# A change to a kernel

A Trainium2 kernel in raw Bass. Each change is traced through the code before it is run; then its result is given, and at the end why.

## The inputs

From the reference program:

~~~python
D_MODEL = 1024
BATCH = 1
SEQ = 256
DEPTH = 2
DEC_BATCH = 8
DEC_SEQ = 1
PAST_LEN = 2048
PAGE_SIZE = 128
N_MIXERS = 2
N_LRU_LAYERS = (DEPTH + 1) // 2
N_MLSTM_LAYERS = DEPTH // 2
CONV_W = 4
D_RNN = D_MODEL
LRU_BLOCKS = 16
LRU_BW = D_RNN // LRU_BLOCKS
LRU_C = 8.0
M_INNER = 2 * D_MODEL
M_HEADS = 4
M_HD = M_INNER // M_HEADS
QKV_BS = 4
M_CHUNK = 64
N_KEYS = 128
N_EXPERTS = N_KEYS * N_KEYS
P_HEADS = 8
P_DKEY = 256
P_HALF = P_DKEY // 2
P_TOPK = 16
PEER_BLOCK = 256
EPS = 1e-6
kernel_name = 'hybrid_rglru_mlstm_peer_adaln_step'
~~~

The reference program's inputs, by name, type and shape:

~~~text
x_prompt: float32 [1, 256, 1024]
x_sample: float32 [8, 1, 1024]
c_prompt: float32 [1, 1024]
c_sample: float32 [8, 1024]
state_lru_h: float32 [1, 8, 1024]
state_lru_conv: float32 [1, 8, 3, 1024]
state_mlstm_C: float32 [1, 8, 4, 512, 512]
state_mlstm_n: float32 [1, 8, 4, 512]
state_mlstm_m: float32 [1, 8, 4]
state_mlstm_conv: float32 [1, 8, 3, 2048]
w_ada: float32 [2, 1024, 6144]
b_ada: float32 [2, 6144]
norm_mix: float32 [2, 1024]
norm_ffn: float32 [2, 1024]
norm_f: float32 [1024]
lru_w_in: float32 [1, 1024, 2048]
lru_conv_w: float32 [1, 4, 1024]
lru_conv_b: float32 [1, 1024]
lru_w_a: float32 [1, 16, 64, 64]
lru_b_a: float32 [1, 1024]
lru_w_i: float32 [1, 16, 64, 64]
lru_b_i: float32 [1, 1024]
lru_lambda: float32 [1, 1024]
lru_w_out: float32 [1, 1024, 1024]
ml_w_in: float32 [1, 1024, 4096]
ml_conv_w: float32 [1, 4, 2048]
ml_conv_b: float32 [1, 2048]
ml_w_q: float32 [1, 512, 4, 4]
ml_w_k: float32 [1, 512, 4, 4]
ml_w_v: float32 [1, 512, 4, 4]
ml_w_ig: float32 [1, 6144, 4]
ml_b_ig: float32 [1, 4]
ml_w_fg: float32 [1, 6144, 4]
ml_b_fg: float32 [1, 4]
ml_skip: float32 [1, 2048]
ml_ln_g: float32 [1, 2048]
ml_w_out: float32 [1, 2048, 1024]
peer_w_q: float32 [2, 1024, 2048]
peer_keys: float32 [2, 8, 2, 128, 128]
peer_u: float32 [2, 16384, 1024]
peer_v: float32 [2, 16384, 1024]
~~~

## The kernel

This version passes the check below. Parts that the changes do not touch are left out, as marked.

~~~python
from contextlib import ExitStack
import concourse.bass as bass
from concourse import mybir
ALU = mybir.AluOpType
ACT = mybir.ActivationFunctionType
F32 = mybir.dt.float32
F32R = mybir.dt.float32r
U32 = mybir.dt.uint32
AX_X = mybir.AxisListType.X
P = 128
TILE = 1024
SLOTS = 8
HALVES = 4
PAIRS = SLOTS // 2
BANK = 512
LRU_C = 8.0
EPS = 1e-6
# ... lines 18 to 20 left out
MIXED = (72, 120)
# ... lines 22 to 52 left out
def decoder_step(nc, stream, cols_d, consts_d, c_d, x_d, lru_h_d, lru_conv_d, ml_conv_d, ml_n_d, gates_d, C_d,
                 y_o, lru_h_o, lru_conv_p_o, lru_conv_s_o, ml_conv_p_o, ml_conv_s_o, n_p_o, n_s_o, m_o,
                 C_p_o, C_s_o):
    NC, TOK = x_d.shape[1], x_d.shape[2]
    NSMP = lru_conv_d.shape[3]
    NPR = TOK - NSMP
    KM = ml_conv_d.shape[1]
    D, M_INNER = NC * P, KM * P
    HEADS = 4
    HC = KM // HEADS
    MHD = M_INNER // HEADS
    NSEQ = NSMP + 1
    KEYS = P
# ... lines 66 to 68 left out
    FIRST, NTILES = tile_plan(D, D, M_INNER, 2, KEYS)
    HALF = half_plan(D, D, M_INNER, KEYS)
# ... lines 71 to 73 left out
    with ExitStack() as ctx:
        def sb(name, shape, dt=F32):
            return ctx.enter_context(nc.sbuf_tensor(name, shape, dt))
        def sem(name):
            return ctx.enter_context(nc.semaphore(name))
# ... lines 79 to 89 left out
        ident, iota, ones = (consts[:, i * P:(i + 1) * P] for i in range(3))
        causal = consts[:, 3 * P:4 * P]
        lam8 = sb("lam8", [P, NC])
        v_pick = sb("v_pick", [2 * NSMP, NSMP], F32R)
# ... lines 94 to 104 left out
        w_hi, w_lo = w_parts[:, 0], w_parts[:, 1]
        g_hi, g_lo = g_parts[:, 0], g_parts[:, 1]
        ps = ctx.enter_context(nc.psum_tensor("ps", [P, 8, BANK], F32))
# ... lines 108 to 127 left out
        def col(name, i=0, n=1):
            return cols[:, COL[name][0] + i:COL[name][0] + i + n]
# ... lines 130 to 148 left out
        hT = vT
# ... lines 150 to 159 left out
        GB = RB + M_INNER
# ... lines 161 to 183 left out
        hsq = scr(2048, KM, NPR)
        hstd = big(GB + 384, HEADS, NPR)
# ... lines 186 to 192 left out
        S = big(TB + 16 * TOK, NB, 16, KEYS)
# ... lines 194 to 268 left out
        cp_copied = sem("cp_copied")
        cp_stored = sem("cp_stored")
        sbc_done = sem("sbc_done")
        sqn_ready = sem("sqn_ready")
        sden_done = sem("sden_done")
        C_in = [sem(f"C_in{i}") for i in range(CBUFS)]
# ... lines 275 to 281 stand in the diff
        qs_ready = sem("qs_ready")
        C_scaled = sem("C_scaled")
        C_new = sem("C_new")
        rd_scaled = sem("rd_scaled")
        rd_ready = sem("rd_ready")
        rd_summed = sem("rd_summed")
        hn_ready = sem("hn_ready")
# ... lines 289 to 295 left out
        mu_done = sem("mu_done")
        hc_ready = sem("hc_ready")
        hsq_ready = sem("hsq_ready")
        var_done = sem("var_done")
        hvar_ready = sem("hvar_ready")
        hstd_ready = sem("hstd_ready")
        z_ready = sem("z_ready")
# ... lines 303 to 320 left out
        hi_ready = sem("hi_ready")
        lo_ready = [sem("lo_even_ready"), sem("lo_odd_ready")]
# ... lines 323 to 328 left out
        def mixed(l, row):
            return l == 0 and MIXED[0] <= row < MIXED[1]
        def u_tile_at(l, row):
            if mixed(l, row):
                k = 2 * (row - MIXED[0])
                return FIRST["u0_ada1"] + k, HALF["u0_ada1"] + 2 * k
            name, k = ("u0_end", row - MIXED[1]) if l == 0 and row >= MIXED[1] else (f"u{l}", row)
            return FIRST[name] + k, HALF[name] + 2 * k
        def half_of(n, half):
# ... lines 338 to 345 stand in the diff
        block = ctx.enter_context(nc.Block())
        GROUPS = TOK // 4
        VS_AT = 4 * (KM // 4)
        N_STORES = 10
        @block.sync
        def _(sp):
# ... lines 352 to 356 left out
            def rounds_of_pairs(first, end):
                with sp.Fori(first, end) as r:
# ... lines 359 to 365 left out
            def half_C(C, u):
                return C[u // 2][:, u % 2 * 2 * MHD:(u % 2 + 1) * 2 * MHD]
            def flat(v):
                return v.rearrange("p a b -> p (a b)")
            def load_C(u):
                sp.dma_start(flat(Cbuf[u % CBUFS]), half_C(C_d, u)).then_inc(C_in[u % CBUFS], 16)
            rounds = NTILES // 2 // PAIRS
            z0 = FIRST["ml_z"] // 2
# ... lines 374 to 381 left out
            for u in range(UNITS):
                sp.wait_ge(C_new, u + 1)
                sp.dma_start(half_C(C_s_o, u), flat(Cbuf[u % CBUFS])).then_inc(C_out[u % CBUFS], 16)
# ... lines 385 to 398 left out
            rounds_of_pairs(again, rounds)
            pairs(rounds * PAIRS, NTILES // 2)
        @block.tensor
        def _(pe):
            def need(n0, k, r=0):
                pe.wait_ge(pair_in[(n0 + k) // 2 % PAIRS], (r + (n0 + k) // SLOTS + 1) * 16)
            def w_at(n0, k, c):
                return ring[:, (n0 + k) % SLOTS, c * P:(c + 1) * P]
            def begins(ins, n0, k):
                if (n0 + k) % 2 == 0:
# ... lines 409 to 418 stand in the diff
                        if v_row is None:
                            x_hi, x_lo = h_hi[:, c, :], h_lo[:, c, :]
                            first, end = start and c == 0, stop and c == NC - 1
                        else:
                            x_hi, x_lo = g_hi[:, v_row % 2, :], g_lo[:, v_row % 2, :]
                            out, first, end = ps[:, c, 0:TOK], start, stop
                        if norm is not None:
                            pe.wait_ge(h_ready, norm * NC + c + 1)
                        last = mm(out, w[0], x_hi, first, False)
                        if c == 0:
                            begins(last, n, 0)
                        mm(out, w[0], x_lo, False, False)
                        last = mm(out, w[1], x_hi, False, end)
                    last.then_inc(half_used, 1)
            def norm_sum(n):
                for c in range(NC):
                    pe.wait_ge(squares_done, n * NC + c + 1)
                    last = mm(ps[:, 0, 0:TOK], ones, sq[:, c, :], c == 0, c == NC - 1)
                last.then_inc(ssq_done, 1)
            def residual_out(name, rhs, KC, chunk_ready=None):
                per = KC // NC
                for m in range(NC):
                    for t in range(per):
                        k = m * per + t
                        need(FIRST[name], k)
                        for c in range(NC):
                            if m == 0 and chunk_ready:
                                pe.wait_ge(chunk_ready, c + 1)
                            last = mm(ps[:, m, 0:TOK], w_at(FIRST[name], k, c), rhs[:, t * NC + c, :],
                                      t == 0 and c == 0, t == per - 1 and c == NC - 1)
                            if c == 0:
                                begins(last, FIRST[name], k)
                last.then_inc(out_done, 1)
            def ada_tile(n, c, j0, rounds=0):
                for half in range(2):
                    j = j0 + half
                    pe.wait_ge(lo_ready[half], rounds * SLOTS + (j // 2 + 1))
# ... lines 456 to 461 left out
            def ada_part(l, copied, at):
                for half in range(2):
                    pe.wait_ge(ada_copied, copied + (half + 1))
# ... lines 465 to 476 left out
            for k in range(2 * NC):
                if k >= 4:
                    pe.wait_ge((lin_x, lin_y)[k % 2], (k - 4) // 2 + 1)
                split_chunk(ps[:, k % 4, 0:TOK], n0 + 3 * k, HALF["lru_in"] + 6 * k,
                            norm=0 if k == 0 else None)
                if k > 0 and 2 * k % NC == 0:
                    part = 1 + 2 * k // NC
# ... lines 484 to 492 left out
            for g in range(2):
                for c in range(NC):
# ... lines 495 to 497 left out
                    if n == 0:
                        begins(mm(ps[:, 0, NPR:TOK], w_at(n0, 0, 0), xr[:, 0, NPR:TOK]), n0, 0)
                        last = mm(ps[:, 0, 0:NPR], w_at(n0, 0, 0), xr[:, 0, 0:NPR])
                    else:
                        last = mm(ps[:, n % 6, 0:TOK], w_at(n0, g, c), xr[:, c, :])
# ... lines 503 to 505 left out
            def peer(l):
                norm_sum(2 * l + 1)
                n0 = FIRST[f"wq{l}"]
                for k in range(2 * PH):
                    if k >= 4:
                        pe.wait_ge(pq_ready[l], k - 3)
                    split_chunk(ps[:, k % 4, 0:TOK], n0 + k, HALF[f"wq{l}"] + 2 * k,
                                norm=2 * l + 1 if k == 0 else None)
                n0 = FIRST[f"keys{l}"]
# ... lines 515 to 517 left out
                for b, (t0, nb) in enumerate(BLOCKS):
                    for q in range(4):
                        if n >= 4:
                            pe.wait_ge(sc_ready[l], n - 3)
                        for i in range(4):
                            k = 4 * q + i
                            last = mm(ps[0:nb, 4 + n % 4, i * P:(i + 1) * P], pq[:, k, t0:t0 + nb],
                                      w_at(n0, k // 8, k % 8))
                            if n == 0 and i == 0:
# ... lines 527 to 533 stand in the diff
                        mix = mixed(l, row)
                        if l == 0 and row == MIXED[1] + 1:
                            ada_part(1, 2 * 11, 5 * NC * NSEQ).then_inc(ada_done, 1)
# ... lines 537 to 551 stand in the diff
                    with pe.Fori(1, 6) as r:
                        u_rows(r, MIXED[0])
                    u_rows(0, MIXED[1])
                for b, (t0, nb) in enumerate(BLOCKS):
                    pe.wait_ge(picks_ready[l], b + 1)
                    for i in range(3):
                        last = nc.tensor.transpose(ps[:, 4 + b, i * P:i * P + nb], picks[0:nb, b, i, :],
                                                   ident[0:nb, 0:nb])
                    last.then_inc(pickT_done[l], 1)
                def route(r, s):
# ... lines 562 to 566 left out
                    for i in range(4):
                        last = mm(ps[:, s, i:BANK:4], oh_j[s][:, i, :], oh_i[s][:, i, :])
                    last.then_inc(route_done[l], 1)
                pe.wait_ge(g_ready[l], KEYS)
                for s in range(OH):
                    route(0, s)
                with pe.Fori(1, GROUPS // OH) as r:
# ... lines 574 to 577 left out
                n0 = FIRST[f"v{l}"]
                pe.wait_ge(routed[l], GROUPS)
                pe.wait_ge(mod_ready, 3)
                def v_rows(r, first=False, end=False):
                    for k in range(SLOTS):
                        pe.wait_ge(g_lo_ready[l], r * SLOTS + (k + 1))
                        split_chunk(None, n0 + k, HALF[f"v{l}"] + 2 * k, r, first and k == 0, end and k == SLOTS - 1, k)
                v_rows(0, first=True)
                with pe.Fori(1, KEYS // SLOTS - 1) as r:
# ... lines 587 to 654 left out
            for hd in range(HEADS):
                pick = ident[0:HEADS, hd:hd + 1].to_broadcast([HEADS, P])
                half = slice(hd % 2 * NPR, (hd % 2 + 1) * NPR)
# ... lines 658 to 677 left out
            for hd in range(HEADS):
                if hd >= 2:
                    pe.wait_ge(num_read, hd - 1)
                for e in range(HC):
                    o = ps[:, hd % 2 * 2 + e // 2, e % 2 * NPR:(e % 2 + 1) * NPR]
                    e0 = (hd * HC + e) * P
                    mm(o, vt[:, 0, e0:e0 + P], Sw[:, hd, 0:NPR])
                    last = mm(o[:, P:NPR], vt[:, 1, e0:e0 + P], Sw[:, hd, NPR:NPR + P], False, True, True)
                last.then_inc(num_done, 1)
            pe.wait_ge(sqn_ready, 1)
            for hd in range(HEADS):
                for c in range(HC):
                    last = mm(ps[:, 7, P + hd * NSMP:P + (hd + 1) * NSMP], ones, qn[:, hd * HC + c, :],
                              c == 0, c == HC - 1)
# ... lines 692 to 696 left out
            def prompt_C(n):
                hd = n // HC
                if n >= 2:
                    pe.wait_ge(cp_copied, n - 1)
                for t in range(2):
                    mm(ps[:, 7, NPR + n:NPR + n + 1], kt[:, t, n * P:(n + 1) * P], ones[:, 0:1], t == 0, t == 1)
                for t in range(2):
                    last = mm(ps[:, 5 + n % 2, :], kt[:, t, n * P:(n + 1) * P],
                              vt[:, t, hd * MHD:(hd + 1) * MHD], t == 0, t == 1)
                last.then_inc(cp_done, 1)
            def spread_v(m):
                b, hd = m // HEADS, m % HEADS
                if m >= 2:
                    pe.wait_ge(C_new, 2 * (m - 2) + 2)
                mm(ps[:, m % 2, :], v_pick[:, b:b + 1].to_broadcast([2 * NSMP, P]),
                   v_stack[:, hd * MHD:(hd + 1) * MHD]).then_inc(vb_done, 1)
            def read_C(m):
                b, hd = m // HEADS, m % HEADS
                at = 2 * HEADS * NSMP // 2 - 1 - (hd * NSMP + b)
# ... lines 716 to 726 stand in the diff
            for m in range(NSMP * HEADS):
                if m + 1 < NSMP * HEADS:
                    spread_v(m + 1)
                if m < KM:
                    if m >= 2:
                        pe.wait_ge(z_ready, m - 1)
                    split_chunk(ps[:, 2 + m % 2, 0:TOK], n0 + m, HALF["ml_z"] + 2 * m)
                if m >= 1:
# ... lines 735 to 747 stand in the diff
                last = nc.tensor.transpose(ps[:, 0, e * HEADS * NSMP:(e + 1) * HEADS * NSMP],
                                           Cq[0:HEADS * NSMP, e * P:(e + 1) * P],
                                           ident[0:HEADS * NSMP, 0:HEADS * NSMP])
# ... lines 751 to 757 stand in the diff
            residual_out("ml_out", hT, KM)
            peer(1)
            norm_sum(4)
        @block.scalar
        def _(act):
            def flat(v):
                return v.rearrange("p c t -> p (c t)")
            def func(to, of, f, **kw_):
                return nc.scalar.activation(to, of, f, **kw_)
            def high(n, j0, rounds=0):
                act.wait_ge(pair_in[n // 2 % PAIRS], (rounds + n // SLOTS + 1) * 16)
                for half in range(2):
                    j = j0 + half
                    if j >= HALVES or not isinstance(rounds, int):
                        act.wait_ge(half_used, rounds * (2 * SLOTS) + (j - HALVES + 1))
                    func(w_hi[:, j % HALVES, :], half_of(n, half), ACT.Copy).then_inc(hi_ready, 1)
            def tile_used(j0, rounds=0):
                act.wait_ge(half_used, rounds * (2 * SLOTS) + (j0 + 2))
# ... lines 776 to 785 left out
            def norm(n, stage=None):
                for c in range(NC):
                    if n > 0:
                        act.wait_ge(x_ready, (n - 1) * NC + c + 1)
                    func(sq[:, c, :], x[:, c, :], ACT.Square).then_inc(squares_done, 1)
                if stage:
                    for t in range(2):
                        high(FIRST[stage] + t, HALF[stage] + 2 * t)
                act.wait_ge(ms_ready, n + 1)
                func(rstd, rstd, ACT.Sqrt).then_inc(rms_ready, 1)
# ... lines 796 to 808 left out
            func(lam8[:], col("lru_lambda", 0, NC), ACT.Abs).then_inc(lam_abs, 1)
# ... lines 810 to 812 left out
            n0, j0 = FIRST["lru_in"], HALF["lru_in"]
# ... lines 814 to 823 left out
            for g, (to, bias) in enumerate(((ra, "lru_b_a"), (ig, "lru_b_i"))):
                for c in range(NC):
                    n = g * NC + c
                    act.wait_ge(lgate_done, n + 1)
                    func(to[:, c, :], ps[:, n % 6, 0:TOK], ACT.Sigmoid, bias=col(bias, c)).then_inc(lgate_act, 1)
            act.wait_ge(loga_ready, 1)
            for hf in HALVES_OF_NC:
                func(flat(ra[:, hf, :]), flat(la[:, hf, :]), ACT.Exp).then_inc(a_ready, 1)
            for i, hf in enumerate(HALVES_OF_NC):
                act.wait_ge(a_ready, i + 1)
                func(flat(la[:, hf, :]), flat(la[:, hf, :]), ACT.Tanh, scale=-1.0).then_inc(a_ready, 1)
            for i, hf in enumerate(HALVES_OF_NC):
                act.wait_ge(tt_ready, i + 1)
                func(flat(la[:, hf, :]), flat(la[:, hf, :]), ACT.Sqrt).then_inc(sqrt_ready, 1)
            def peer(l):
# ... lines 839 to 844 left out
                n0, j0 = FIRST[f"wq{l}"], HALF[f"wq{l}"]
# ... lines 846 to 864 left out
                def rows(r, first_row):
                    for row in range(first_row, first_row + SLOTS):
                        mix = mixed(l, row)
                        rounds = r * 2 if mix else r
# ... lines 869 to 916 left out
                n0, j0 = FIRST[f"v{l}"], HALF[f"v{l}"]
                def v_rows(r):
                    for k in range(SLOTS):
                        high(n0 + k, j0 + 2 * k, r)
                        if not (isinstance(r, int) and k < 2):
                            act.wait_ge(half_used, r * (2 * SLOTS) + (j0 + 2 * k - 2))
# ... lines 923 to 930 left out
            n0, j0 = FIRST["ml_x"], HALF["ml_x"]
# ... lines 932 to 941 left out
            for j, to in enumerate((qT, kT, vT)):
                for c in range(KM):
                    act.wait_ge(qkv_done, n + 1)
                    func(to[:, c, :], ps[:, 4 + n % 4, 0:TOK], ACT.Copy,
                         scale=float(MHD) ** -0.5 if j == 1 else 1.0).then_inc(qkv_act, 1)
# ... lines 947 to 952 left out
            for to, factor, nblocks in ((kt, float(MHD) ** -0.5, 2), (vt, 1.0, 3)):
                for b in range(nblocks):
                    nb = BLOCKS[b][1]
                    for q in range(KM // 4):
# ... lines 957 to 960 left out
                        else:
                            o = slice(q * BANK, (q + 1) * BANK)
                            func(v_stack[:, o], ps[0:2 * NSMP, n % 4, :], ACT.Copy,
                                 scale=col("v_sign")[0:2 * NSMP]).then_inc(v_signed, 1)
# ... lines 965 to 972 left out
            func(flat(srow[0:HEADS]), flat(srow[0:HEADS]), ACT.Exp).then_inc(srow_exp, 1)
# ... lines 974 to 981 left out
            n0, j0 = FIRST["ml_z"], HALF["ml_z"]
            for k in range(2):
                high(n0 + k, j0 + 2 * k)
            def scale_C(m):
                b, hd = m // HEADS, m % HEADS
                for q in range(2):
                    u = 2 * m + q
                    act.wait_ge(C_in[u % CBUFS], 16 * (u // CBUFS + 1))
                    C_u = flat(Cbuf[u % CBUFS])
                    func(C_u, C_u, ACT.Copy, scale=bc[:, hd, 0, b:b + 1]).then_inc(C_scaled, 1)
            def scale_rd(m):
# ... lines 993 to 996 left out
                func(rd[m % 2], Cbuf[2 * m % CBUFS][:, 0, :], ACT.Copy, scale=qs[:, hd * HC, b:b + 1])\
# ... lines 998 to 1001 left out
                func(rd_more, Cbuf[(2 * m + 1) % CBUFS][:, 0, :], ACT.Copy, scale=qs[:, hd * HC + 2, b:b + 1])\
                    .then_inc(rd_scaled, 1)
            scale_C(0)
            for m in range(NSMP * HEADS):
                if 1 <= m <= KM:
                    k = m - 1
                    if k + 2 < KM:
                        high(n0 + k + 2, j0 + 2 * k + 4)
                    tile_used(j0 + 2 * k)
                    func(z[:, k, :], ps[:, 2 + k % 2, 0:TOK], ACT.Silu).then_inc(z_ready, 1)
# ... lines 1012 to 1015 left out
                    n = m // 2
                    act.wait_ge(cp_done, n + 1)
                    if n >= 1:
                        act.wait_ge(cp_stored, 16 * n)
                    func(Cst, ps[:, 5 + n % 2, :], ACT.Copy).then_inc(cp_copied, 1)
# ... lines 1021 to 1036 stand in the diff
        @block.gpsimd
        def _(pool):
            def joined(v):
                return v.rearrange("p c j b -> p c (j b)")
            def flat(v):
                return v.rearrange("p a b -> p (a b)")
            def low_rows(l):
                j0 = HALF[f"u{l}"]
                pool.wait_ge(lo_ready[1], j0 // 2)
# ... lines 1046 to 1051 stand in the diff
                            .then_inc(lo_ready[1], 1)
            def differences(l):
                iota3 = iota.unsqueeze(1).to_broadcast([P, BY_ACT, KEYS])
                def build(r, s):
                    if not (isinstance(r, int) and r == 0):
                        pool.wait_ge(route_done[l], r * OH + (s + 1 - OH))
                    i3 = pickT[:, 0, bass.ds(r * (4 * OH) + 4 * s, BY_ACT)].unsqueeze(2)\
                        .to_broadcast([P, BY_ACT, KEYS])
                    nc.gpsimd.tensor_tensor(oh_i[s][:, 0:BY_ACT, :], iota3, i3, ALU.subtract)\
# ... lines 1061 to 1064 left out
                with pool.Fori(1, GROUPS // OH) as r:
# ... lines 1066 to 1086 left out
            def low_z(k):
                j = HALF["ml_z"] + 2 * k + 1
                pool.wait_ge(hi_ready, j + 1)
                nc.gpsimd.tensor_tensor(w_lo[:, j % HALVES, :], half_of(FIRST["ml_z"] + k, 1),
                                        w_hi[:, j % HALVES, :].bitcast(F32), ALU.subtract).then_inc(lo_ready[1], 1)
            def sum_rd(m):
                pool.wait_ge(rd_ready, 2 * m + 2)
                nc.gpsimd.tensor_tensor(rd[m % 2], rd[m % 2], rd_more, ALU.add).then_inc(rd_summed, 1)
            def finish_h(k):
                pool.wait_ge(hn_ready, 2 * k + 2)
                pool.wait_ge(skip_ready, KM)
                of = (slice(None), slice(2 * k, 2 * k + 2), slice(0, NPR))
                nc.gpsimd.tensor_tensor(hT[of], hT[of], xc[of], ALU.add).then_inc(hn_skipped, 1)
                pool.wait_ge(hn_skipped, k + 1)
                nc.gpsimd.tensor_tensor(hT[of], hT[of], z[of], ALU.mult).then_inc(hn_gated, 1)
            pool.wait_ge(lo_ready[1], HALF["ml_z"] // 2)
            for k in range(2):
                low_z(k)
            for m in range(NSMP * HEADS):
                if m >= 1:
# ... lines 1107 to 1116 stand in the diff
            low_rows(1)
            differences(1)
            pool.wait_ge(y_ready, 1)
            pool.dma_start(y_o, h_raw[4]).then_inc(stores, 16)
            pool.wait_ge(stores, 16 * 7)
            pool.wait_ge(ml_conv_stored, 16 * 2)
# ... lines 1123 to 1126 left out
        def _(dve):
            count = [0]
            def link(ins):
                count[0] += 1
                ins.then_inc(dve_seq, 1)
                dve.wait_ge(dve_seq, count[0])
            vec = nc.vector
# ... lines 1134 to 1145 stand in the diff
                tile_used(j0)
                for half in range(2):
                    vec.tensor_copy(ada_rows[l][half][0:2 * NSEQ, :], ps[0:2 * NSEQ, 4 + half, :])\
                        .then_inc(ada_copied, 1)
            def minus_softplus(out, raw, e, z_, z2, p, scale_):
                link(ts(z_, e, 2.0, None, ALU.add))
                link(vec.reciprocal(z_, z_))
                link(tt(z_, z_, e, ALU.mult))
                link(tt(z2, z_, z_, ALU.mult))
                link(ts(p, z2, 1.0 / (2 * N_LOG1P + 1), None, ALU.mult))
                for i in range(N_LOG1P - 1, 0, -1):
                    link(stt(p, p, 1.0 / (2 * i + 1), z2, ALU.add, ALU.mult))
                link(stt(p, p, 1.0, z_, ALU.add, ALU.mult))
                link(ts(out, raw, 0.0, None, ALU.min))
                link(stt(out, p, -2.0, out, ALU.mult, ALU.add))
                if scale_ != 1.0:
                    link(ts(out, out, scale_, None, ALU.mult))
            def over_tokens(v, n):
                return v.unsqueeze(2).to_broadcast([P, v.shape[1], n])
            def norm(n, gain, l, part, stage):
                low(FIRST[stage], HALF[stage])
                h = h_raw[n]
                shift = mod[l][:, part * NC:(part + 1) * NC, :]
                link(stt(scale, mod[l][:, (part + 1) * NC:(part + 2) * NC, :], 1.0,
                         over_tokens(col(gain, 0, NC), NSEQ), ALU.add, ALU.mult))
                dve.wait_ge(ssq_done, n + 1)
                ts(rstd, ps[:, 0, 0:TOK], 1.0 / D, EPS, ALU.mult, ALU.add).then_inc(ms_ready, 1)
                dve.wait_ge(rms_ready, n + 1)
                link(vec.reciprocal(rstd, rstd))
                hs_ = h[:, :, NPR:TOK]
                link(tt(hs_, x[:, :, NPR:TOK], rstd[:, NPR:TOK].unsqueeze(1).to_broadcast([P, NC, NSMP]), ALU.mult))
                link(tt(hs_, hs_, scale[:, :, 1:NSEQ], ALU.mult))
                tt(hs_, hs_, shift[:, :, 1:NSEQ], ALU.add).then_inc(h_made, 1)
                for c in range(NC + 2):
                    if c < NC:
                        stt(h[:, c, 0:NPR], x[:, c, 0:NPR], scale[:, c, 0:1], rstd[:, 0:NPR], ALU.mult, ALU.mult)\
# ... lines 1182 to 1185 left out
                    if c >= 2:
                        dve.wait_ge(h_hi_ready, n * (NC + 1) + c)
                        stt(h_lo[:, c - 2, 0:NPR], h[:, c - 2, 0:NPR], shift[:, c - 2, 0:1],
                            h_hi[:, c - 2, 0:NPR].bitcast(F32), ALU.add, ALU.subtract).then_inc(h_ready, 1)
# ... lines 1190 to 1221 left out
            def modulation(l, first, n, seen):
                tt(mod[l][:, first:first + n, :],
                   ps[:, 7, first * NSEQ:(first + n) * NSEQ].rearrange("p (c s) -> p c s", s=NSEQ),
                   over_tokens(col(f"b_ada{l}", first, n), NSEQ), ALU.add).then_inc(mod_ready, 1)
# ... lines 1226 to 1229 left out
            n0, j0 = FIRST["lru_in"], HALF["lru_in"]
# ... lines 1231 to 1251 left out
            for i, hf in enumerate(HALVES_OF_NC):
                dve.wait_ge(a_ready, i + 3)
                link(tt(bx[:, hf, :], ra[:, hf, :], ra[:, hf, :], ALU.mult))
                stt(la[:, hf, :], bx[:, hf, :], 1.0, la[:, hf, :], ALU.add, ALU.mult).then_inc(tt_ready, 1)
            link(tt(stmp, ra[:, :, NPR:TOK], h0, ALU.mult))
            dve.wait_ge(lin_y, NC)
            for c in range(NC + 1):
                if c in (0, NC // 2):
# ... lines 1260 to 1263 left out
                    tt(xr[:, hf, NPR:TOK], bx[:, hf, NPR:TOK], stmp[:, hf, :], ALU.add)
                if c < NC:
                    vec.tensor_tensor_scan(xr[:, c, 0:NPR], ra[:, c, 0:NPR], bx[:, c, 0:NPR], 0.0, ALU.mult, ALU.add)\
# ... lines 1267 to 1271 left out
            def peer(l):
                norm(2 * l + 1, f"norm_ffn{l}", l, 3, f"wq{l}")
                for k in range(1, 2 * PH):
                    low(FIRST[f"wq{l}"] + k, HALF[f"wq{l}"] + 2 * k)
                rows = [0]
                def low_row():
                    row = rows[0]
                    if row < KEYS:
# ... lines 1280 to 1286 stand in the diff
                            copy_part(1, u_tile_at(l, row - 1)[1] + 2)
                        rows[0] += 1
                for _ in range(2):
                    low_row()
                for b, (t0, nb) in enumerate(BLOCKS):
                    Sb, V, I = S[0:nb, b], vals[0:nb], idx[0:nb]
                    cd, tp, ps_ = cand[0:nb], top[0:nb], pos[0:nb]
                    def top16(v, i, of, n):
                        for k in range(n):
                            if k % (n // 2) == 0:
                                low_row()
                            last = vec.max(v[:, k, 0:8], of[:, k, :])
                        link(last)
                        for k in range(n):
                            if k % (n // 2) == 0:
                                low_row()
                            last = vec.max_index(i[:, k, 0:8], v[:, k, 0:8], of[:, k, :])
                        link(last)
                        for k in range(n):
                            if k % (n // 2) == 0:
                                low_row()
                            last = vec.match_replace(of[:, k, :], v[:, k, 0:8], of[:, k, :], LOWEST)
                        link(last)
                        for k in range(n):
                            if k % (n // 2) == 0:
                                low_row()
                            last = vec.max(v[:, k, 8:16], of[:, k, :])
                        link(last)
                        for k in range(n):
                            if k % (n // 2) == 0:
                                low_row()
                            last = vec.max_index(i[:, k, 8:16], v[:, k, 8:16], of[:, k, :])
# ... lines 1319 to 1329 left out
                    tt(picks[0:nb, b, 2, :].rearrange("p (a k) -> p a k", a=PH), tp,
                       tp[:, :, 0:1].to_broadcast([nb, PH, TOPK]), ALU.subtract).then_inc(top_ready[l], 1)
# ... lines 1332 to 1381 left out
                dve.wait_ge(g_ready[l], KEYS)
# ... lines 1383 to 1392 left out
                def v_rows(r):
                    for k in range(SLOTS):
                        low(FIRST[f"v{l}"] + k, HALF[f"v{l}"] + 2 * k, r)
                        dve.wait_ge(g_hi_ready[l], r * SLOTS + (k + 1))
                        tt(g_lo[:, k % 2, :], BIG[:, bass.ds(r * (SLOTS * TOK) + k * TOK, TOK)],
                           g_hi[:, k % 2, :].bitcast(F32), ALU.subtract).then_inc(g_lo_ready[l], 1)
                with dve.Fori(0, KEYS // SLOTS) as r:
# ... lines 1400 to 1402 left out
            norm(2, "norm_mix1", 1, 0, "ml_x")
            link(vec.memset(xm[:, :, 0:3], 0.0))
            dve.wait_ge(ml_inputs_in, 16 * 3)
            for k in range(1, KM + 1):
                if k < KM:
                    low(FIRST["ml_x"] + k, HALF["ml_x"] + 2 * k)
# ... lines 1409 to 1412 left out
            vec.tensor_copy(xm_twice.rearrange("p c (r b) -> p c r b", r=2),
                            xms[:, :, 3, :].unsqueeze(2).to_broadcast([P, KM, 2, NSMP])).then_inc(xm_twice_ready, 1)
            H_ = slice(0, HEADS)
            dve.wait_ge(gate_done, 1)
            vec.tensor_copy(Frow[0:2 * HEADS], ps[0:2 * HEADS, 4, 0:TOK]).then_inc(gate_rows, 1)
            ts(irow[H_], ps[H_, 4, 0:TOK], col("ml_b_ig")[H_], None, ALU.add)
            dve.wait_ge(gate_done, 2)
            ts(frow[H_], ps[H_, 5, 0:TOK], col("ml_b_fg")[H_], None, ALU.add).then_inc(gate_raw, 1)
            vec.tensor_copy(qs, qT[:, :, NPR:TOK]).then_inc(qs_ready, 1)
# ... lines 1422 to 1428 stand in the diff
            link(vec.tensor_tensor_scan(Frow[H_, 0:NPR], t_c[H_, 0:NPR], zero[H_, 0:NPR], 0.0, ALU.add, ALU.add))
            link(tt(Grow[H_, 0:NPR], irow[H_, 0:NPR], Frow[H_, 0:NPR], ALU.subtract))
            link(vec.tensor_tensor_scan(frow[H_, 0:NPR], Grow[H_, 0:NPR], Grow[H_, 0:NPR], 0.0, ALU.max, ALU.max))
            tt(mrow[H_, 0:NPR], Frow[H_, 0:NPR], frow[H_, 0:NPR], ALU.add)
            fs, is_, ms = t_c[H_, NPR:TOK], irow[H_, NPR:TOK], mrow[H_, NPR:TOK]
            link(tt(fs, fs, col("ml_m0", 0, NSMP)[H_], ALU.add))
            link(tt(ms, fs, is_, ALU.max))
            tt(srow[H_, 0, :], fs, ms, ALU.subtract)
            tt(srow[H_, 1, :], is_, ms, ALU.subtract)
            ts(srow[H_, 2, :], ms, -1.0, None, ALU.mult).then_inc(rows_ready, 1)
            for q in range(KM // 4):
# ... lines 1440 to 1442 left out
                stt(vq, v_raw[0:2 * NSMP, q * BANK:(q + 1) * BANK], col("v_low")[0:2 * NSMP], vq.bitcast(F32),
                    ALU.mult, ALU.add).then_inc(v_stacked, 1)
            dve.wait_ge(bcast_done, 1)
            for hd in range(HEADS):
                M = ps[:, 4 + hd // 2, hd % 2 * NPR:(hd % 2 + 1) * NPR]
                stt(Wt[:, hd, 0:P], M[:, 0:P], -1.0, causal, ALU.mult, ALU.add)
                ts(Wt[:, hd, P:NPR], M[:, P:NPR], -1.0, None, ALU.mult)
                stt(Wt[:, hd, NPR:NPR + P], M[:, P:NPR], -1.0, causal, ALU.mult, ALU.add)
            dve.wait_ge(gcol_done, 1)
            vec.tensor_copy(gcol, ps[:, 6, 0:2 * HEADS]).then_inc(wexp_in, 1)
            dve.wait_ge(sbc_done, 1)
            link(vec.tensor_copy(bc.rearrange("p a b c -> p (a b c)"), ps[:, 7, 0:HEADS * 3 * NSMP]))
            def per_head(v):
                return v.rearrange("p (a c) b -> p a c b", a=HEADS)
            def factor_of(i):
                return bc[:, :, i, :].unsqueeze(2).to_broadcast([P, HEADS, HC, NSMP])
# ... lines 1459 to 1461 left out
            link(tt(nst, nst, kw, ALU.add))
# ... lines 1463 to 1476 left out
            for i in range(2):
                e = flat(em[:, 2 * i:2 * i + 2, :])
                link(stt(e, ps[:, 4 + i, :], -1.0, e, ALU.mult, ALU.max))
                link(tt(e, ps[:, 4 + i, :], e, ALU.max))
            for hd in range(HEADS):
                link(vec.reciprocal(em[:, hd, :], em[:, hd, :]))
                dve.wait_ge(num_done, hd + 1)
                tt(hT[:, hd * HC:(hd + 1) * HC, 0:NPR],
                   ps[:, hd % 2 * 2:hd % 2 * 2 + 2, :].rearrange("p a (b t) -> p (a b) t", b=2),
                   em[:, hd:hd + 1, :].to_broadcast([P, HC, NPR]), ALU.mult).then_inc(num_read, 1)
            dve.wait_ge(sden_done, 1)
            sd = ps[:, 7, P:P + HEADS * NSMP].rearrange("p (a b) -> p a b", a=HEADS)
            link(stt(sden, sd, -1.0, bc[:, :, 2, :], ALU.mult, ALU.max))
            link(tt(sden, sd, sden, ALU.max))
            link(vec.reciprocal(sden, sden))
            for k in range(2):
                low(FIRST["ml_z"] + k, HALF["ml_z"] + 2 * k, halves=1)
            def update_C(m):
                b, hd = m // HEADS, m % HEADS
                dve.wait_ge(vb_done, m + 1)
                for q in range(2):
                    u = 2 * m + q
                    dve.wait_ge(C_scaled, u + 1)
                    for i in range(2):
                        C_i = Cbuf[u % CBUFS][:, i, :]
                        last = stt(C_i, ps[:, m % 2, :], kw[:, hd * HC + 2 * q + i, b:b + 1], C_i, ALU.mult, ALU.add)
                    last.then_inc(C_new, 1)
            def sum_rd(m):
                b, hd = m // HEADS, m % HEADS
                for q, to in enumerate((rd[m % 2], rd_more)):
                    u = 2 * m + q
                    dve.wait_ge(rd_scaled, u + 1)
                    stt(to, Cbuf[u % CBUFS][:, 1, :], qs[:, hd * HC + 2 * q + 1, b:b + 1], to, ALU.mult, ALU.add)\
                        .then_inc(rd_ready, 1)
            for m in range(NSMP * HEADS):
                update_C(m)
                if m >= 1:
# ... lines 1514 to 1539 stand in the diff
            vec.tensor_copy(Cq[0:HEADS * NSMP], ps[0:HEADS * NSMP, 4, :]).then_inc(Cq_copied, 1)
            def each_chunk(v):
                return v.unsqueeze(2).to_broadcast([P, HEADS, HC, NSMP])
            def each_sample(name):
                return col(name, 0, KM).unsqueeze(2).to_broadcast([P, KM, NSMP])
            def head_sum(to, bank):
                link(vec.tensor_reduce(to, ps[:, bank, 0:KM * NSMP].rearrange("p (a c b) -> p a b c", a=HEADS, c=HC),
                                       AX_X, ALU.add))
            hs_ = hT[:, :, NPR:TOK]
# ... lines 1549 to 1563 stand in the diff
            dve.wait_ge(skip_ready, KM)
            link(tt(hs_, hs_, xc[:, :, NPR:TOK], ALU.add))
            tt(hs_, hs_, z[:, :, NPR:TOK], ALU.mult).then_inc(mly_ready, 1)
            dve.wait_ge(lo_ready[1], HALF["wq1"] // 2)
            residual(2, 1, 2)
            peer(1)
            dve.wait_ge(ssq_done, 5)
            ts(rstd, ps[:, 0, 0:TOK], 1.0 / D, EPS, ALU.mult, ALU.add).then_inc(ms_ready, 1)
            dve.wait_ge(rms_ready, 5)
            link(vec.reciprocal(rstd, rstd))
            for c in range(NC):
                last = stt(h_raw[4][:, c, :], x[:, c, :], col("norm_f", c), rstd, ALU.mult, ALU.mult)
            last.then_inc(y_ready, 1)
def kernel(**inputs):
# ... lines 1578 to 1582 left out
    T, D = xpr.shape[1:]
    B = xsm.shape[0]
    DR, MI = a["lru_w_out"].shape[1], a["ml_w_out"].shape[1]
    NC, KM = D // P, MI // P
# ... lines 1587 to 1693 left out
~~~

## The check

Each version is built for the chip and then run in the instruction-level simulator with its race detector on. The run must end, and the outputs must be finite and agree with the reference within bounds. A version can fail by a data race, a semaphore race, a deadlock, NaN or inf, wrong values, a read of memory that it has not written, or a refusal by the build. The simulator fills memory that was never written with NaN and refuses most reads of bytes that still belong to an earlier tile.

## Change 1, to the kernel above

~~~diff
--- before.py
+++ after.py
@@ -275,7 +275,6 @@
         C_out = [sem(f"C_out{i}") for i in range(CBUFS)]
         vb_done = sem("vb_done")
         xm_twice_ready = sem("xm_twice_ready")
-        v_sel_ready = sem("v_sel_ready")
         v_signed = sem("v_signed")
         v_stacked = sem("v_stacked")
         one_col_ready = sem("one_col_ready")
@@ -338,8 +337,10 @@
             return ring[:, n % SLOTS, half * BANK:(half + 1) * BANK]
         def C_uses(i):
             return len(range(i, UNITS, CBUFS))
-        AT_MU, AT_CENTRE, AT_SQUARE, AT_VAR, AT_MS, AT_SQRT, AT_SCALE = 17, 18, 19, 21, 22, 23, 24
+        AT_MU, AT_CENTRE, AT_SQUARE, AT_VAR, AT_MS, AT_SQRT = 17, 18, 19, 21, 22, 23
+        AT_RECIPROCAL, AT_GAIN, AT_FINISH = 24, 25, 26
         POOL_ROWS = MIXED[0]
+        lo_by_pool = sem("lo_by_pool")
         lam_abs = sem("lam_abs")
         ml_conv_stored = sem("ml_conv_stored")
         npr_ready = sem("npr_ready")
@@ -409,10 +410,13 @@
                     ins.then_inc(pairs_used, 1)
             def mm(out, lhsT, rhs, start=True, stop=True, shared=False):
                 return nc.tensor.matmul(out, lhsT, rhs, start=start, stop=stop, skip_group_check=shared)
-            def split_chunk(out, n, j0, rounds=0, start=True, stop=True, v_row=None, norm=None):
+            def split_chunk(out, n, j0, rounds=0, start=True, stop=True, v_row=None, norm=None, first_half=None):
                 for half in range(2):
                     j = j0 + half
-                    pe.wait_ge(lo_ready[half], rounds * SLOTS + (j // 2 + 1))
+                    if half == 0 and first_half:
+                        pe.wait_ge(first_half[0], first_half[1])
+                    else:
+                        pe.wait_ge(lo_ready[half], rounds * SLOTS + (j // 2 + 1))
                     for i in range(4):
                         c = 4 * half + i
                         w = (w_hi[:, j % HALVES, i * P:(i + 1) * P], w_lo[:, j % HALVES, i * P:(i + 1) * P])
@@ -527,7 +531,7 @@
                                 begins(last, n0, 0)
                         last.then_inc(sc_done[l], 1)
                         n += 1
-                def u_rows(r, first_row):
+                def u_rows(r, first_row, by_pool=False):
                     for k in range(SLOTS):
                         row = first_row + k
                         n, j = u_tile_at(l, row)
@@ -537,15 +541,20 @@
                         rounds = r * 2 if mix else r
                         if not (isinstance(r, int) and row + SLOTS * r < 4):
                             pe.wait_ge(g_ready[l], r * SLOTS + (row - 3))
-                        split_chunk(ps[:, row % 4, 0:TOK], n, j, rounds)
+                        split_chunk(ps[:, row % 4, 0:TOK], n, j, rounds,
+                                    first_half=(lo_by_pool, r * (SLOTS // 2) + (l * POOL_ROWS // 2 + k // 2 + 1))
+                                    if by_pool and k % 2 == 0 else None)
                         if mix:
                             if k == 0 and not (isinstance(r, int) and r == 0):
                                 ada_part(1, r * 2 + 10, (r - 1) * (NC * NSEQ))
                             ada_tile(n + 1, k, j + 2, rounds)
                 pe.wait_ge(sc_ready[l], n)
-                u_rows(0, 0)
-                with pe.Fori(1, (MIXED[0] if l == 0 else KEYS) // SLOTS) as r:
-                    u_rows(r, 0)
+                u_rows(0, 0, True)
+                with pe.Fori(1, POOL_ROWS // SLOTS) as r:
+                    u_rows(r, 0, True)
+                if l == 1:
+                    with pe.Fori(POOL_ROWS // SLOTS, KEYS // SLOTS) as r:
+                        u_rows(r, 0)
                 if l == 0:
                     assert SLOTS == NC
                     u_rows(0, MIXED[0])
@@ -716,11 +725,10 @@
                 pe.wait_ge(rd_summed, m + 1)
                 mm(ps[0:HEADS * NSMP, 4, :], one_col[:, at:at + HEADS * NSMP], rd[m % 2],
                    m == 0, m == NSMP * HEADS - 1).then_inc(C_read, 1)
-            def head_sums(i, src, ready):
-                for hd in (2 * i, 2 * i + 1):
-                    o = ps[:, 2 + i, hd % 2 * NPR:(hd % 2 + 1) * NPR]
-                    for c in range(HC):
-                        last = mm(o, ones, src[:, hd * HC + c, 0:NPR], c == 0, c == HC - 1)
+            def head_sum(hd, src, ready):
+                o = ps[:, 2 + hd // 2, hd % 2 * NPR:(hd % 2 + 1) * NPR]
+                for c in range(HC):
+                    last = mm(o, ones, src[:, hd * HC + c, 0:NPR], c == 0, c == HC - 1)
                 last.then_inc(ready, 1)
             n0 = FIRST["ml_z"]
             spread_v(0)
@@ -735,13 +743,12 @@
                     read_C(m - 1)
                 if m % 2 == 0:
                     prompt_C(m // 2)
-                for i in range(2):
-                    if m == AT_MU + i:
-                        pe.wait_ge(z_ready, KM)
-                        head_sums(i, hT, mu_done)
-                    if m == AT_VAR + i:
-                        pe.wait_ge(hsq_ready, i + 1)
-                        head_sums(i, hsq, var_done)
+                if AT_MU <= m < AT_MU + HEADS:
+                    pe.wait_ge(z_ready, KM)
+                    head_sum(m - AT_MU, hT, mu_done)
+                if AT_VAR <= m < AT_VAR + HEADS:
+                    pe.wait_ge(hsq_ready, m - AT_VAR + 1)
+                    head_sum(m - AT_VAR, hsq, var_done)
             read_C(NSMP * HEADS - 1)
             pe.wait_ge(Cq_copied, 1)
             for e in range(HC):
@@ -751,7 +758,7 @@
             last.then_inc(Cq_turned, 1)
             pe.wait_ge(hT_ready, 1)
             mm(ps[:, 2, 0:KM * NSMP], ones, hT[:, :, NPR:TOK]).then_inc(mu_done, 1)
-            pe.wait_ge(hsq_ready, 3)
+            pe.wait_ge(hsq_ready, HEADS + 1)
             mm(ps[:, 3, 0:KM * NSMP], ones, hsq_s).then_inc(var_done, 1)
             pe.wait_ge(mly_ready, 1)
             pe.wait_ge(hn_gated, KM // 2)
@@ -1021,16 +1028,16 @@
                 if KM <= m < KM + KM // 2:
                     for c in (2 * (m - KM), 2 * (m - KM) + 1):
                         func(xc[:, c, :], xc[:, c, :], ACT.Copy, scale=col("ml_skip", c)).then_inc(skip_ready, 1)
-                for i in range(2):
-                    if m == AT_SQUARE + i:
-                        act.wait_ge(hc_ready, i + 1)
-                        func(hsq[:, 8 * i:8 * i + 8, :], hT[:, 8 * i:8 * i + 8, 0:NPR], ACT.Square)\
-                            .then_inc(hsq_ready, 1)
-                    if m == AT_SQRT + i:
-                        act.wait_ge(hvar_ready, i + 1)
-                        func(flat(hstd[:, 2 * i:2 * i + 2]), flat(hstd[:, 2 * i:2 * i + 2]), ACT.Sqrt)\
-                            .then_inc(hstd_ready, 1)
-            act.wait_ge(hvar_ready, 3)
+                if AT_SQUARE <= m < AT_SQUARE + HEADS:
+                    hd = m - AT_SQUARE
+                    act.wait_ge(hc_ready, hd + 1)
+                    func(hsq[:, hd * HC:(hd + 1) * HC, :], hT[:, hd * HC:(hd + 1) * HC, 0:NPR], ACT.Square)\
+                        .then_inc(hsq_ready, 1)
+                if AT_SQRT <= m < AT_SQRT + HEADS:
+                    hd = m - AT_SQRT
+                    act.wait_ge(hvar_ready, hd + 1)
+                    func(hstd[:, hd, :], hstd[:, hd, :], ACT.Sqrt).then_inc(hstd_ready, 1)
+            act.wait_ge(hvar_ready, HEADS + 1)
             func(flat(std_s), flat(std_s), ACT.Sqrt).then_inc(hstd_ready, 1)
             peer(1)
             norm(4)
@@ -1046,6 +1053,11 @@
                 with pool.Fori(0, POOL_ROWS // SLOTS) as r:
                     for k in range(SLOTS):
                         j = j0 + 2 * k + 1
+                        if k % 2 == 0:
+                            pool.wait_ge(hi_ready, r * (2 * SLOTS) + j)
+                            nc.gpsimd.tensor_tensor(w_lo[:, (j - 1) % HALVES, :], half_of(FIRST[f"u{l}"] + k, 0),
+                                                    w_hi[:, (j - 1) % HALVES, :].bitcast(F32), ALU.subtract)\
+                                .then_inc(lo_by_pool, 1)
                         pool.wait_ge(hi_ready, r * (2 * SLOTS) + (j + 1))
                         nc.gpsimd.tensor_tensor(w_lo[:, j % HALVES, :], half_of(FIRST[f"u{l}"] + k, 1),
                                                 w_hi[:, j % HALVES, :].bitcast(F32), ALU.subtract)\
@@ -1107,10 +1119,10 @@
                     sum_rd(m - 1)
                 if 1 <= m < KM - 1:
                     low_z(m + 1)
-                if m > AT_SCALE:
-                    finish_h(m - AT_SCALE - 1)
+                if m >= AT_FINISH:
+                    finish_h(m - AT_FINISH)
             sum_rd(NSMP * HEADS - 1)
-            for k in range(NSMP * HEADS - AT_SCALE - 1, KM // 2):
+            for k in range(NSMP * HEADS - AT_FINISH, KM // 2):
                 finish_h(k)
             pool.wait_ge(npr_ready, 1)
             pool.dma_start(n_p_o, npr).then_inc(stores, 16)
@@ -1134,12 +1146,12 @@
             tt, ts, stt = vec.tensor_tensor, vec.tensor_scalar, vec.scalar_tensor_tensor
             def flat(v):
                 return v.rearrange("p c t -> p (c t)")
-            def low(n, j0, r=0, halves=2):
+            def low(n, j0, r=0, halves=2, rows_of=1):
                 for half in range(halves):
                     j = j0 + half
                     dve.wait_ge(hi_ready, r * (2 * SLOTS) + (j + 1))
                     tt(w_lo[:, j % HALVES, :], half_of(n, half), w_hi[:, j % HALVES, :].bitcast(F32),
-                       ALU.subtract).then_inc(lo_ready[half], 1)
+                       ALU.subtract).then_inc(lo_ready[half], rows_of)
             def tile_used(j0):
                 dve.wait_ge(half_used, j0 + 2)
             def copy_part(l, j0):
@@ -1280,7 +1292,10 @@
                         n, j = u_tile_at(l, row)
                         if row == POOL_ROWS:
                             dve.wait_ge(lo_ready[1], j // 2)
-                        low(n, j, halves=1 if row < POOL_ROWS else 2)
+                        if row >= POOL_ROWS:
+                            low(n, j)
+                        elif row % 2 == 1:
+                            low(n, j, halves=1, rows_of=2)
                         if mixed(l, row):
                             low(n + 1, j + 2)
                         if l == 0 and row > MIXED[0] and mixed(l, row - 1) and row % SLOTS == 0:
@@ -1422,7 +1437,7 @@
             vec.tensor_copy(kw, kT[:, :, NPR:TOK]).then_inc(qs_ready, 1)
             link(vec.memset(one_col, 0.0))
             vec.memset(one_col[:, HEADS * NSMP - 1:HEADS * NSMP], 1.0).then_inc(one_col_ready, 1)
-            tt(v_pick[:], ident[0:2 * NSMP, 0:NSMP], ident[0:2 * NSMP, NSMP:2 * NSMP], ALU.add).then_inc(v_sel_ready, 1)
+            tt(v_pick[:], ident[0:2 * NSMP, 0:NSMP], ident[0:2 * NSMP, NSMP:2 * NSMP], ALU.add)
             dve.wait_ge(gate_exp, 2)
             link(vec.memset(zero[H_], 0.0))
             minus_softplus(t_c[H_], frow[H_], exp_f[H_], t_a[H_], t_b[H_], Frow[H_], 1.0)
@@ -1514,26 +1529,26 @@
                     sum_rd(m - 1)
                 if 1 <= m < KM - 1:
                     low(FIRST["ml_z"] + m + 1, HALF["ml_z"] + 2 * m + 2, halves=1)
-                for i in range(2):
-                    part = hT[:, 8 * i:8 * i + 8, 0:NPR]
-                    if m == AT_CENTRE + i:
-                        dve.wait_ge(mu_done, i + 1)
-                        for j in range(2):
-                            ph = part[:, j * HC:(j + 1) * HC]
-                            last = stt(ph, ps[:, 2 + i, j * NPR:(j + 1) * NPR].unsqueeze(1)
-                                       .to_broadcast([P, HC, NPR]), -1.0 / MHD, ph, ALU.mult, ALU.add)
-                        last.then_inc(hc_ready, 1)
-                    if m == AT_MS + i:
-                        dve.wait_ge(var_done, i + 1)
-                        ts(flat(hstd[:, 2 * i:2 * i + 2]), ps[:, 2 + i, :], 1.0 / MHD, EPS, ALU.mult, ALU.add)\
-                            .then_inc(hvar_ready, 1)
-                    if m == AT_SCALE + i:
-                        dve.wait_ge(hstd_ready, i + 1)
-                        hs_ = hstd[:, 2 * i:2 * i + 2]
-                        link(vec.reciprocal(hs_, hs_))
-                        for c in range(8 * i, 8 * i + 8):
-                            stt(hT[:, c, 0:NPR], hT[:, c, 0:NPR], col("ml_ln_g", c), hstd[:, c // HC, :],
-                                ALU.mult, ALU.mult).then_inc(hn_ready, 1)
+                if AT_CENTRE <= m < AT_CENTRE + HEADS:
+                    hd = m - AT_CENTRE
+                    dve.wait_ge(mu_done, hd + 1)
+                    ph = hT[:, hd * HC:(hd + 1) * HC, 0:NPR]
+                    stt(ph, ps[:, 2 + hd // 2, hd % 2 * NPR:(hd % 2 + 1) * NPR].unsqueeze(1)
+                        .to_broadcast([P, HC, NPR]), -1.0 / MHD, ph, ALU.mult, ALU.add).then_inc(hc_ready, 1)
+                if AT_MS <= m < AT_MS + HEADS:
+                    hd = m - AT_MS
+                    dve.wait_ge(var_done, hd + 1)
+                    ts(hstd[:, hd, :], ps[:, 2 + hd // 2, hd % 2 * NPR:(hd % 2 + 1) * NPR], 1.0 / MHD, EPS,
+                       ALU.mult, ALU.add).then_inc(hvar_ready, 1)
+                if m >= AT_RECIPROCAL and (m - AT_RECIPROCAL) % 2 == 0:
+                    hd = (m - AT_RECIPROCAL) // 2
+                    dve.wait_ge(hstd_ready, hd + 1)
+                    link(vec.reciprocal(hstd[:, hd, :], hstd[:, hd, :]))
+                if m >= AT_GAIN and (m - AT_GAIN) % 2 == 0:
+                    hd = (m - AT_GAIN) // 2
+                    for c in range(hd * HC, (hd + 1) * HC):
+                        stt(hT[:, c, 0:NPR], hT[:, c, 0:NPR], col("ml_ln_g", c), hstd[:, hd, :],
+                            ALU.mult, ALU.mult).then_inc(hn_ready, 1)
             sum_rd(NSMP * HEADS - 1)
             vec.tensor_copy(npr, ps[:, 7, NPR:NPR + KM]).then_inc(npr_ready, 1)
             dve.wait_ge(C_read, NSMP * HEADS)
@@ -1549,15 +1564,15 @@
             dve.wait_ge(Cq_turned, 1)
             tt(per_head(hs_), ps[:, 0, 0:KM * NSMP].rearrange("p (c a b) -> p a c b", a=HEADS, c=HC),
                each_chunk(sden), ALU.mult).then_inc(hT_ready, 1)
-            dve.wait_ge(mu_done, 3)
+            dve.wait_ge(mu_done, HEADS + 1)
             head_sum(mu_s, 2)
             link(ts(mu_s, mu_s, -1.0 / MHD, None, ALU.mult))
             link(tt(per_head(hs_), per_head(hs_), each_chunk(mu_s), ALU.add))
             tt(hsq_s, hs_, hs_, ALU.mult).then_inc(hsq_ready, 1)
-            dve.wait_ge(var_done, 3)
+            dve.wait_ge(var_done, HEADS + 1)
             head_sum(std_s, 3)
             ts(std_s, std_s, 1.0 / MHD, EPS, ALU.mult, ALU.add).then_inc(hvar_ready, 1)
-            dve.wait_ge(hstd_ready, 3)
+            dve.wait_ge(hstd_ready, HEADS + 1)
             link(vec.reciprocal(std_s, std_s))
             link(tt(per_head(hs_), per_head(hs_), each_chunk(std_s), ALU.mult))
             link(tt(hs_, hs_, each_sample("ml_ln_g"), ALU.mult))
~~~

### Trace

1. Hunks, in order.
- `v_sel_ready` is dropped and `lo_by_pool` added. The AT_ constants become MU 17, CENTRE 18, SQUARE 19, VAR 21, MS 22, SQRT 23, RECIPROCAL 24, GAIN 25, FINISH 26.
- `split_chunk` gains `first_half`, another wait for half 0.
- PE `u_rows`: even rows below `POOL_ROWS` = 72 wait on `lo_by_pool`; the layer 1 loop is split at 9.
- `head_sums` (two heads, one whole bank) becomes `head_sum` (one head, half of bank `2 + hd // 2`); later waits go from 3 to 5.
- ACT squares and roots per head.
- Pool writes `w_lo` half 0 for even rows; `finish_h` starts at m = 26.
- DVE `low` gains `rows_of`; odd rows add 2 to `lo_ready[0]`.
- The `v_pick` write loses its increment.
- DVE centres, forms the variance, takes reciprocals and applies gains per head, reading banks 2 and 3.

2. Sizes: KM = 16, HC = 4, HEADS = 4, NPR = 256, and m runs 0..31. Heads 0 and 1 share bank 2 (columns 0:256 and 256:512), heads 2 and 3 share bank 3. All use 128 partitions.

3. Does `lo_by_pool` count correctly? Pool adds 4 per round over 9 rounds, 36 per layer. PE waits for `r*4 + l*36 + k//2 + 1`.
- l = 0, r = 0, k = 0 needs 1; r = 4, k = 2 needs 18; r = 8, k = 6 needs 36; l = 1 starts at 37 and ends at 72. These match the increments.
- Pool's wait is `hi_ready >= r*16 + j` with `j = j0 + 2k + 1`. ACT's `high` for half index j0 + 2k raises `hi_ready` to that index plus 1, so the value matches.
- Reuse of the `w_lo` slot is covered because `high` waits `half_used >= j - HALVES + 1` first.
- The operands are SBUF, in the same form as Pool's half 1 subtract, so GpSimd may take them.

4. Does `lo_ready[0]` still meet its waits? Let B = j0 // 2. Row 1 raises it to B + 2, and PE needs `j//2 + 1` = B + 2. Row 71 gives B + 72, and row 72 by DVE gives B + 73, as PE needs. No printed wait lies on B + 1, B + 3 and so on, the values a jump of 2 skips. The counts close. The l = 1 loop `Fori(9, 16)` covers rows 72..127 with the plain wait.

5. Could the new split deadlock? Pool row k half 0 needs ACT `high`, which needs PE two rows back. PE odd rows need DVE's `low`, which needs the same ACT. Every dependency points to an earlier row, so no cycle forms.

6. Is `v_pick` still ordered before `spread_v`? The diff removes no wait on `v_sel_ready`, so it had none. PE's `pe.wait_ge(sqn_ready, 1)` and the `num_read` waits come before `spread_v(0)`. `num_read` is raised by DVE after many `link` waits that follow the `v_pick` write. The write now carries no increment of its own, and order rests on later DVE completions, such as `link(vec.memset(zero[H_], 0.0))`. No fault is shown here.

7. Do the mean sums collide with the centring? PE writes mu of head hd at m = 17 + hd, after only `pe.wait_ge(z_ready, KM)`. DVE at m = 18 waits `mu_done >= 1` and reads `ps[:, 2, 0:256]`. PE at m = 18 writes `ps[:, 2, 256:512]` for head 1.
- PE's waits up to m = 18 are `C_new >= 2*(19-2)+2 = 36` in `spread_v(19)`, `rd_summed >= 18` in `read_C(17)` and `cp_copied >= 8`.
- `C_new` 36 comes from `update_C(17)`.
- `rd_summed` 18 needs `rd_ready >= 36`, which comes from DVE `sum_rd(17)` in trip 18. That is issued before the centring `stt` of the same trip.
- So PE's head 1 matmuls and DVE's read of head 0 are released by nearly the same event, and nothing orders them. PE has no wait on `hc_ready`.
- The Trainium skill, page "PSUM — Partial Sum Buffer", states that two engines on one bank and quadrant collide even on disjoint columns.
- The passing code filled both halves before its single increment and wrote bank 3 while DVE read bank 2. That separation is gone.
- This is an unordered same-bank pair on every schedule.

8. The same pattern recurs.
- At m = 20, PE writes mu of head 3 into `ps[:, 3, 256:512]` while DVE reads head 2 from `ps[:, 3, 0:256]`.
- At m = 22, PE writes var of head 1 in bank 2 while DVE's `ts` reads var of head 0 there.
- At m = 24, the same happens in bank 3.

9. Does var overwrite mu too early?
- Var of head hd waits `hsq_ready >= hd + 1`, which follows `hc_ready >= hd + 1`, which follows DVE's read of those columns. Same-byte reuse is ordered.
- Var of head 0 at m = 21 against DVE's bank 2 read at trip 19: `spread_v(22)` needs `C_new >= 42`, from `update_C(20)`, later on DVE than that read.
- Each group's four matmuls are contiguous on PE, so `start` clears no open group's bits. If only bytes were compared, the values would come out right.

10. Does the scaling schedule cover all heads?
- Reciprocals fall at m = 24, 26, 28, 30 for hd 0..3. Roots fall at 23..26, each behind `hvar_ready` from m = 22..25.
- Gains fall at m = 25, 27, 29, 31, giving `hn_ready` 4, 8, 12, 16. Each follows the linked reciprocal.
- The gain rewrites `hT` after ACT's square has read it, ordered through `hsq_ready`, `var_done`, `hvar_ready` and `hstd_ready`.

11. Does `finish_h` block the loop?
- Pool trip m runs `finish_h(m - 26)`, which needs `hn_ready >= 2k + 2`.
- k = 0, 1 need 2 and 4 (DVE trip 25). k = 2 at m = 28 needs 6 (trip 27). k = 4 at m = 30 needs 10 (trip 29). k = 5 at m = 31 needs 12 (trip 29).
- The tail k = 6, 7 needs 14 and 16 (trip 31), after `sum_rd(31)`.
- Each need comes from an earlier DVE trip, so no cycle arises, and k = 0..7 are all run.

12. Tail counts: `mu_done`, `hsq_ready`, `var_done`, `hvar_ready` and `hstd_ready` each take four loop increments and then a fifth, matching `HEADS + 1`. PE's final write to bank 2 waits `hT_ready`, raised by DVE after its loop reads.

13. Weighing. The semaphore counts and loop coverage close, and no cycle appears. The fault that remains is step 7: PE's `head_sum(1, hT, mu_done)` writes bank 2 with no order against DVE's centring read of head 0 in the same bank. It is first met at m = 18 and repeated at 20, 22 and 24. The bytes are disjoint, so a pass remains possible only if the detector compares addresses alone. The check counts a PSUM bank conflict as a data race, and the forecast is failure in that way.

Verdict before the run: it fails with a data race (chance of passing: 17 in 100).

### Result

The version failed with a data race.

~~~text
PsumBankConflict: PSUM bank conflict (core 0): PE WRITE(ps) and the earlier DVE READ(ps) both use PSUM bank 2, partitions 0-31, and nothing orders them: the earlier instruction is DVE instruction #1950 and engine PE is only synchronized with DVE instructions through #1949.
Prior Instruction I-15016 : DVE TensorScalarPtr wait:S[mu_done]>=1 out=[dt.float32@BIG_set+17328:[[33792, 128], [264, 4], [1, 256]]] in=[dt.float32@ps_set+1024:[[4096, 128], [0, 4], [1, 256]], -0.001953125, dt.float32@BIG_set+17328:[[33792, 128], [264, 4], [1, 256]]] op0=AluOpType.mult reverse0=False op1=AluOpType.add reverse1=False apply_transpose=False is_tensor_scalar_addr=False is_scalar_tensor_tensor=True is_tensor_tensor_scan=False negate_second_output=False  update:S[hc_ready]++1
Current Instruction I-5495 :  PE Matmult wait:S[z_ready]>=16 out=[dt.float32@ps_set+1280:[[4096, 128], [1, 256]]] in=[dt.float32@BIG_set+18384:[[33792, 128], [1, 256]], dt.float32@consts_set+256:[[512, 128], [1, 128]]] start_tensor_calc=True stop_tensor_calc=False tile_size=(128, 128) tile_position=(0, 0) 
~~~

## Trying a fix

Step 7 found it: DVE #1950 reads ps from element 1024 (bank 2, head 0), PE writes from 1280 (head 1), and PE knows DVE only through #1949. Alternating heads between banks 2 and 3 also mends step 8 and needs no new wait.

~~~diff
--- before.py
+++ after.py
@@ -727,5 +727,5 @@
                    m == 0, m == NSMP * HEADS - 1).then_inc(C_read, 1)
             def head_sum(hd, src, ready):
-                o = ps[:, 2 + hd // 2, hd % 2 * NPR:(hd % 2 + 1) * NPR]
+                o = ps[:, 2 + hd % 2, hd // 2 * NPR:(hd // 2 + 1) * NPR]
                 for c in range(HC):
                     last = mm(o, ones, src[:, hd * HC + c, 0:NPR], c == 0, c == HC - 1)
@@ -1534,10 +1534,10 @@
                     dve.wait_ge(mu_done, hd + 1)
                     ph = hT[:, hd * HC:(hd + 1) * HC, 0:NPR]
-                    stt(ph, ps[:, 2 + hd // 2, hd % 2 * NPR:(hd % 2 + 1) * NPR].unsqueeze(1)
+                    stt(ph, ps[:, 2 + hd % 2, hd // 2 * NPR:(hd // 2 + 1) * NPR].unsqueeze(1)
                         .to_broadcast([P, HC, NPR]), -1.0 / MHD, ph, ALU.mult, ALU.add).then_inc(hc_ready, 1)
                 if AT_MS <= m < AT_MS + HEADS:
                     hd = m - AT_MS
                     dve.wait_ge(var_done, hd + 1)
-                    ts(hstd[:, hd, :], ps[:, 2 + hd // 2, hd % 2 * NPR:(hd % 2 + 1) * NPR], 1.0 / MHD, EPS,
+                    ts(hstd[:, hd, :], ps[:, 2 + hd % 2, hd // 2 * NPR:(hd // 2 + 1) * NPR], 1.0 / MHD, EPS,
                        ALU.mult, ALU.add).then_inc(hvar_ready, 1)
                 if m >= AT_RECIPROCAL and (m - AT_RECIPROCAL) % 2 == 0:
~~~

Adjacent PE and DVE trips now use different banks. A bank returns two trips later: at m = 19 `read_C(18)` waits `rd_summed >= 19`, which follows DVE `sum_rd(18)` in trip 19, after the trip 18 read. The same chain covers m = 20 to 24. Values and counts stay as they were, and no wait is added. The risk left is a hidden second fault in layer 1's rows or the scaling, whose counts close in the trace. Chance of passing: 88 in 100.

The patched version passed the check.

The run confirms that alternating heads between banks 2 and 3 lets the simulated check pass; the patched version was not run on a chip. The patch cures the fault, adds no wait, and keeps the per-head split. One wording is false: "Adjacent PE and DVE trips now use different banks". DVE trip 18 and PE trip 19 both use bank 2; the `rd_summed` chain orders them.

## Why change 1 failed

The rule is in the Trainium skill, page "PSUM — Partial Sum Buffer": two engines on one bank and quadrant collide even on disjoint columns. On a chip an overlap in time gives status 1004 and mostly wrong reads.

Before the change, `head_sums` wrote both halves before its one increment, and PE then wrote bank 3 while DVE read bank 2.

The trace in hindsight. Step 7 decided the case, and its counts 36, 18 and 8 recount correctly. The message settles the doubt of step 13: the detector compares banks, not addresses alone. The repeats of step 8 hold by the code, not by a run of their own. Steps 3 to 5 rested on left-out lines (the layer 0 call of `low_rows`, the `HALF` values, the `g_ready` increments), and step 6 inferred the absence of a `v_sel_ready` wait. The patched version keeps that code and `AT_FINISH = 26` and passed, which supports those steps for the simulator only.

To carry over. When a change splits a whole-bank PSUM result into column halves that are signalled separately, check whether the matmul into the second half and the other engine's read of the first half are ordered, in either direction, or lie in different banks. Disjoint columns of one bank and quadrant give no protection.
